# A change to a kernel

A Trainium2 kernel in raw Bass. Each change is traced through the code before it is run; then its result is given, and at the end why.

## The inputs

From the reference program:

~~~python
D_MODEL = 1024
BATCH = 1
SEQ = 512
DEPTH = 2
N_MIXERS = 2
N_CONV_LAYERS = (DEPTH + 1) // 2
N_ATTN_LAYERS = DEPTH // 2
CONV_WIDTH = 3
N_HEADS = 16
HEAD_DIM = D_MODEL // N_HEADS
GRID_W = 64
WIN_H_MAX = 8
WIN_W = 16
D_FF = 4 * D_MODEL
NORM_EPS = 1e-6
kernel_name = "hybrid_shortconv_natten2d_encoder"
_drawn_inputs = setup_inputs
def setup_inputs(seed: int = 0) -> dict:
    key = jax.random.key(seed)
    ks = jax.random.split(key, 16)
    d = D_MODEL
    f32 = jnp.float32
    nrm = lambda k, shp, s: jax.random.normal(k, shp, f32) * s
    return {
        "x": nrm(ks[0], (BATCH, SEQ, d), 1.0),
        "norm_mix": 1.0 + nrm(ks[1], (DEPTH, d), 0.05),
        "conv_w_in": nrm(ks[2], (N_CONV_LAYERS, d, 3 * d), d ** -0.5),
        "conv_w": nrm(ks[3], (N_CONV_LAYERS, CONV_WIDTH, d), CONV_WIDTH ** -0.5),
        "conv_w_out": nrm(ks[4], (N_CONV_LAYERS, d, d), d ** -0.5),
        "attn_w_qkv": nrm(ks[5], (N_ATTN_LAYERS, d, 3 * d), d ** -0.5),
        "attn_rpb": nrm(ks[6], (N_ATTN_LAYERS, N_HEADS, 2 * WIN_H_MAX - 1, 2 * WIN_W - 1), 0.5),
        "attn_w_o": nrm(ks[7], (N_ATTN_LAYERS, d, d), d ** -0.5),
        "norm_mlp": 1.0 + nrm(ks[8], (DEPTH, d), 0.05),
        "mlp_w_up": nrm(ks[9], (DEPTH, d, D_FF), d ** -0.5),
        "mlp_w_down": nrm(ks[10], (DEPTH, D_FF, d), D_FF ** -0.5),
        "norm_final": 1.0 + nrm(ks[11], (d,), 0.05),
    }
def setup_inputs(seed=0):
    import zlib
    import numpy as np
    out = dict(_drawn_inputs(seed))
    spreads = {}
    factors = {}
    for name, (base, spread) in spreads.items():
        noise = np.random.default_rng([zlib.crc32(name.encode()), seed]).standard_normal(out[name].shape)
        drawn = base * np.exp(spread * noise) if base else spread * noise
        out[name] = __import__('jax').numpy.asarray(drawn.astype(out[name].dtype))
    for name, factor in factors.items():
        out[name] = (out[name] * factor).astype(out[name].dtype)
    return out
~~~

## The kernel

This version passes the check below. Parts that the changes do not touch are left out, as marked.

~~~python
import concourse.bass as bass
from concourse import mybir
from contextlib import ExitStack
P = 128
D = 1024
SEQ = 512
KT = D // P
HEADS = 16
HD = D // HEADS
ROWS, GW, WIN = 8, 64, 16
CHUNKS = 4
EPS = 1e-6
MLP_UNITS = 22 + 28 * (CHUNKS - 1)
W_CV = 0
W_B = 16
W_OUT = 24
W_MLP0 = 38
W_V = W_MLP0 + MLP_UNITS
W_QK = W_V + 14
W_WO = W_QK + 16
W_MLP1 = W_WO + 14
W_END = W_MLP1 + MLP_UNITS
SLOTS = 4
X_SLOTS = 4
NORMAL = ("P1", "P2", "P6", "P5", "P7", "P3", "P4")
# ... lines 26 to 33 stand in the diff
N_SECOND = 1 + 2 * CHUNKS
ENDS = (0, CHUNKS, 2 * CHUNKS)
STARTS = (0, 1, CHUNKS + 1)
BY_UNIT = (0, 1, CHUNKS + 1)
FIRST_BANK = {"P1": 0, "P6": 0, "P7": 0, "P4": 0, "P5": 2, "P3": 2, "P2": 4}
UP_BANK = {"P1": 6, "P6": 6, "P7": 6, "P4": 6, "P5": 2, "P3": 2, "P2": 0}
X_SLOT_OF = {"P1": 0, "P2": 1, "P6": 2, "P5": 3}
TARGET = {"P1": (0, 0), "P2": (0, 0), "P6": (0, 1), "P5": (1, 1), "P7": (1, 1), "P3": (0, 1), "P4": (1, 0)}
# ... lines 42 to 60 left out
Y_ROLES = ("Y11", "Y12", "Y21", "Y22")
# ... lines 62 to 104 left out
def qk_unit(j, i):
    return W_QK + 2 * j + i if j else W_V + 4 + i
# ... lines 107 to 136 left out
def encoder(nc, x, x_tok, wave, weights, blocks, sevens, small, gains, rpb, out):
# ... lines 138 to 140 left out
    with ctx:
        def sb(name, shape, dt=f32):
            return ctx.enter_context(nc.sbuf_tensor(name, shape, dt))
        def sem(name):
            return ctx.enter_context(nc.semaphore(name))
        xs = sb("xs", [P, 4, D])
        a_h = sb("a_h", [P, KT, SEQ], f32r)
        a_l = sb("a_l", [P, KT, SEQ], f32r)
        with nc.sbuf_tensor("raw", [P, 6 * D], f32) as raw_all:
            pass
# ... lines 151 to 156 stand in the diff
        gb = sb("gb", [P, D])
        ones = sb("ones", [P, P])
        ident = sb("ident", [P, P])
# ... lines 160 to 165 left out
        def stage(k):
            return raw_all[:, 4 * P * k:4 * P * (k + 1)].rearrange("p (s n) -> p s n", s=4)
# ... lines 168 to 172 left out
        S1 = big[:, 4096:5120].rearrange("p (k t) -> p k t", k=4)
        S2 = big[:, 5120:6144].rearrange("p (k t) -> p k t", k=4)
# ... lines 175 to 177 left out
        def block4(ap):
            return ap.rearrange("p (k t) -> p k t", k=4)
# ... lines 180 to 197 left out
        masked = big[:, 4096:4096 + 2 * BIAS_W]
        sqx = xs.rearrange("p t (a n) -> p (t a) n", a=2)
        xn = [big[:, 4096:5120], big[:, 5120:6144], big[:, 0:1024], big[:, 1024:2048]]
        v_tile = [big[:, 6144 + D * t:6144 + D * (t + 1)] for t in range(4)]
        v_shift = [big[:, 10240 + D * s:10240 + D * (s + 1)] for s in range(4)]
        V_AT = [(v_tile[0], v_tile[1]), (v_shift[0], v_shift[1]), (v_shift[1], v_shift[2]),
                (v_shift[2], v_shift[3])]
        q_h, q_l, k_h, k_l = (sx[:, 4096 + 512 * i:4608 + 512 * i] for i in range(4))
        prob = [big[:, 15360 + PROB_W * n:15360 + PROB_W * (n + 1)] for n in range(2)]
        probT = [big[:, 4096 + D * n:4096 + D * (n + 1)] for n in range(2)]
        head_bias = [big[:, 2 * BIAS_W * n:2 * BIAS_W * (n + 1)].rearrange("p (h k) -> p h k", h=2) for n in range(2)]
        BIAS_AT = [0, 8 * 24, 8 * 24, 8 * 55]
        h_h = hx[:, 0:4096].rearrange("p (k t) -> p k t", k=KT)
        h_l = hx[:, 4096:8192].rearrange("p (k t) -> p k t", k=KT)
# ... lines 212 to 220 stand in the diff
            return (a_l if low else a_h)[:, k:k + 4, t:t + 256]
        def v_part(name, low):
            if name in ("P1", "P2", "P4"):
                return x_quarter({"P1": "X11", "P2": "X12", "P4": "X22"}[name], low)
            at = 2 * D * {"P5": 0, "P6": 1, "P7": 2, "P3": 3}[name] + D * low
            return block4(hx[:, at:at + D])
        def v_out(half, f):
            return big[:, 6144 + 2048 * half:8192 + 2048 * half].rearrange("p (t n) -> p t n", t=2)[:, :, 512 * f:512 * f + 512]
        def s_part(name, low):
            k, t = {"S1": (0, 0), "S2": (4, 0), "S4": (0, 256)}[name]
            return (a_l if low else a_h)[:, k:k + 4, t:t + 256]
        def wo_part(name, low):
            if name in ("P5", "P6", "P3"):
                return s_part({"P5": "S1", "P6": "S2", "P3": "S4"}[name], low)
# ... lines 235 to 245 left out
        def up_pair(name):
            return block4(banks[:, 512 * UP_BANK[name]:512 * UP_BANK[name] + 1024])
        score, tposed, attn_out = [bank[2:4], [bank[1], bank[7]]], bank[4:6], bank[6]
        attn_last = bank[7]
        sums, spread = bank[7][:, 0:4], bank[6]
# ... lines 251 to 256 stand in the diff
            return banks[:, b:b + 1024].rearrange("p (t n) -> p t n", t=2)
        def q_bank(j):
            return 0 if j else 2
# ... lines 260 to 272 left out
        t_dram = [nc.dram_tensor(f"t_sums{i}", [4, P, 2 * D + 16], f32, kind="Internal").ap()[:, :, 0:2 * D] for i in range(2)]
# ... lines 274 to 278 left out
        gb_in = sem("gb_in")
        y_first = {role: sem(f"{role}_first") for role in Y_ROLES}
        y_in = {role: sem(f"{role}_in") for role in Y_ROLES}
        t3_in = sem("t3_in")
        t4_in = sem("t4_in")
        v_in = sem("v_in")
        rows_in = sem("rows_in")
        masked_out = sem("masked_out")
        tiles_in = sem("tiles_in")
        bias_in = [sem(f"bias_in{n}") for n in range(2)]
        stored = sem("stored")
# ... lines 290 to 302 left out
        taken = sem("taken")
# ... lines 304 to 335 left out
        tr_done = sem("tr_done")
# ... lines 337 to 341 left out
        banks_zero = sem("banks_zero")
# ... lines 343 to 357 left out
        s3_hi = sem("s3_hi")
        s3_lo = sem("s3_lo")
# ... lines 360 to 366 stand in the diff
        t_made = [sem(f"t_made{i}") for i in range(2)]
        v_copy = sem("v_copy")
        v_add = sem("v_add")
        v_sum = sem("v_sum")
        v_hi = sem("v_hi")
        v_lo = sem("v_lo")
# ... lines 373 to 377 left out
        def loaded(q, role):
            return (y_in[role], 16 * q) if q else (y_first[role], 16)
        def source(w):
# ... lines 381 to 386 left out
            role, there, count = {"P1": ("Y11", *loaded(q, "Y11")), "P2": ("Y21", *loaded(q, "Y21")),
# ... lines 388 to 405 left out
        def _(sp):
            sp.dma_start(par[:], small).then_inc(par_in, 16)
            for k in range(KT):
                sp.dma_start(xT[:, k, :], x[k]).then_inc(x_in[k], 16)
                if k:
                    sp.dma_start(raw_all[:, 4 * P * k:4 * P * (k + 1)], wave[k]).then_inc(first_in[k], 16)
# ... lines 412 to 419 left out
            def load_ring(first, last):
                for r in range(first, last):
                    sp.wait_ge(w_split, UNIT_OF_RING[r - 4] + 1)
                    if UNIT_OF_RING[r] in (W_V, W_WO):
                        sp.wait_ge(t_made[0 if UNIT_OF_RING[r] == W_V else 1], 16 * 4)
                    sp.dma_start(raw_all[:, D * (r % 4):D * (r % 4 + 1)], ring_source(r)).then_inc(raw_in[r % 4], 16)
# ... lines 426 to 429 left out
            def load_matrix(q, roles=LOAD_ORDER):
                before = {at: role for role, at in ROOMS[q - 1].items()}
                for role in roles:
                    was = before[ROOMS[q][role]]
                    if q == SEQ_ATTN:
                        sp.wait_ge(pv_done, 2 * KT)
                        sp.wait_ge(s_lo["S4"], 2)
# ... lines 437 to 445 left out
                    sp.dma_start(room[ROOMS[q][role]], blocks[q, Y_ROLES.index(role)]).then_inc(y_in[role], 16)
# ... lines 447 to 470 left out
        def _(pool):
            def add_sums(q):
                at = ROOMS[q]
                pool.wait_ge(t_sum, 2 * q + 2)
                pool.wait_ge(w_split, part_end(q, "P1"))
                pool.dma_start(room[at["Y11"]], room[at["T2"]], accum_op=ALU.add).then_inc(t3_in, 16)
                pool.wait_ge(w_split, part_end(q, "P2"))
                pool.dma_start(room[at["Y21"]], room[at["T2"]], accum_op=ALU.add).then_inc(t4_in, 16)
            def load_bias(j):
                if j > 1:
                    pool.wait_ge(s_free, 2 * (j - 1))
                pool.dma_start(head_bias[j % 2], bias_dram[:, 2 * j:2 * j + 2, :]).then_inc(bias_in[j % 2], 16)
# ... lines 483 to 495 left out
                pool.dma_start(bias_dram[:, 2 * j:2 * j + 2, :], masked.rearrange("p (h k) -> p h k", h=2)
                               ).then_inc(masked_out, 16)
# ... lines 498 to 503 stand in the diff
                for blk in (0, 1, 3):
                    col = WIN * blk + c
                    start = min(max(col - WIN // 2, 0), GW - WIN)
                    at, first = start - KEYS[blk][0], start - col + WIN - 1
# ... lines 508 to 557 stand in the diff
            last = N_SECOND - 1
            pool.wait_ge(gb_in, 16)
            pool.wait_ge(xb_lo, 7 * by_block(last) + 7)
            for t in range(2):
                pool.wait_ge(adds, adds_after(last, "P2") - 1 + t)
                pool.tensor_tensor(xg[t][:, 0:512], xs[:, t, 0:512], gb[:, 0:512], ALU.mult).then_inc(xg_ready, 1)
            pool.wait_ge(adds, adds_after(last, "P3"))
# ... lines 565 to 571 left out
        def _(pe):
# ... lines 573 to 576 left out
            def unit(w, b, half=None, ready=None, ks=range(KT)):
                wh, wl = first_form(wh_all, w), first_form(wl_all, w)
                cols = slice(0, SEQ) if half is None else slice(256 * half, 256 * half + 256)
                pe.wait_ge(w_split, w + 1)
                for k in ks:
                    if ready is not None:
                        pe.wait_ge(a_ready, ready + max(k + 1, 2))
                    last = three(bank[b][:, cols], wh[:, k, :], wl[:, k, :], a_h[:, k, cols], a_l[:, k, cols],
                                 k == 0, k == KT - 1, half is not None)
                if half != 0 and KT - 1 in ks:
                    last.then_inc(unit_done, 1)
            def transposes(n, half):
                for t in range(2):
                    pe.wait_ge(xn_odd if t else xn_even, 2 * (n - 1) + half + 1)
                    for k in range(KT):
# ... lines 592 to 594 left out
                        if t and k % 2:
                            last.then_inc(tr_done, 1)
            def second(tc):
                order = order_of(tc)
                for pos, name in enumerate(order):
# ... lines 600 to 619 left out
                    if name == "P4":
                        pe.wait_ge(adds, adds_after(tc, "P3" if tc in ENDS else "P7"))
# ... lines 622 to 652 left out
            def up_seven(n, c):
# ... lines 654 to 656 left out
                for pos, name in enumerate(order):
# ... lines 658 to 664 left out
                    if name in IN_ORDER:
                        pe.wait_ge(in_lo, 4 * n + IN_ORDER.index(name) + 1)
# ... lines 667 to 703 left out
            def v_blocks(name, ks):
                xh, xl = v_part(name, False), v_part(name, True)
                for k in ks:
                    w = W_V + V_UNIT[name] + k // 2
                    wh, wl = second_form(wh_all, w), second_form(wl_all, w)
                    pe.wait_ge(w_split, w + 1)
                    for t in range(2):
                        last = three(bank[V_BANK[name] + t][:], xh[:, k, P * t:P * t + P], xl[:, k, P * t:P * t + P],
                                     wh[:, k % 2, :], wl[:, k % 2, :], k == 0 and name in ("P1", "P2", "P4", "P5"), k == 3, True)
                    if k % 2:
                        last.then_inc(unit_done, 1)
# ... lines 715 to 720 stand in the diff
                for n, b in enumerate(HALVES[half]):
                    c0, nk = KEYS[b]
                    keys = slice(ROWS * c0, ROWS * (c0 + nk))
                    for q, k in ((q_h, k_h), (q_h, k_l), (q_l, k_h)):
                        for par_ in range(2):
                            rows = slice(HD * par_, HD * par_ + HD)
# ... lines 727 to 729 left out
            def prob_transposes(half, j):
                if j == 0:
                    pe.wait_ge(banks_zero, 2)
# ... lines 733 to 735 left out
                for par_ in range(2):
                    for n, b in enumerate(HALVES[half]):
                        at = prob_at(half, par_, n).start
                        for c, (_, width) in enumerate(CHUNKS_OF[b]):
                            t = 2 * n + c
                            last = nc.tensor.transpose(tposed[par_][0:width, P * t:P * t + P],
                                                       prob[half][:, at + P * c:at + P * c + width], ident[:])
                last.then_inc(t_done, 1)
            def values(half, j):
                pe.wait_ge(pt_ready, 2 * j + (half + 1))
                pe.wait_ge(pt_ready_o, 2 * j + (half + 1))
                if half == 0:
                    if j <= 4:
                        pe.wait_ge(hh_hi, j)
                    else:
                        pe.wait_ge(attn_free, j - 4)
                    pe.wait_ge(shift_zero, 1)
                    pe.wait_ge(v_in, 16 * 7 * (1 if j < 4 else 2))
                for n, b in enumerate(HALVES[half]):
                    for c in range(2):
                        for par_ in range(2):
                            rows = slice(HD * par_, HD * par_ + HD)
                            feats = slice(P * j + HD * par_, P * j + HD * par_ + HD)
# ... lines 759 to 811 left out
            for w in range(5, W_OUT):
                if w < 20:
                    pe.wait_ge(taken, w - 3)
                else:
                    pe.wait_ge(h_ready, w - 19)
                unit(w, w % 4)
# ... lines 818 to 820 left out
            v_blocks("P1", range(4))
            pe.wait_ge(a_ready, a_place(2, 0) + KT)
            v_blocks("P2", range(2))
            transposes(2, 1)
            v_blocks("P2", range(2, 4))
# ... lines 826 to 852 stand in the diff
                prob_transposes(1, j)
                values(0, j)
# ... lines 855 to 878 left out
            pe.wait_ge(s_lo["S2"], 2)
            o_blocks("P6", range(4))
            pe.wait_ge(s_lo["S1"], 2)
# ... lines 882 to 886 left out
            pe.wait_ge(s_lo["S4"], 2)
# ... lines 888 to 897 left out
        def _(act):
            def hi(w):
# ... lines 900 to 904 left out
                nc.scalar.activation(wh_all[:, w % SLOTS, :], src, ACT.Copy).then_inc(w_hi, 1)
            def x_first(tc, m):
# ... lines 907 to 909 left out
                nc.scalar.activation(x_part(tc, m // 4, False)[:, m % 4, :], hraw[:, m, 0:256], ACT.Copy).then_inc(x_hi, 1)
            def x_sums(tc, k):
# ... lines 912 to 914 left out
                nc.scalar.activation(x_part(tc, pos_of(tc, "P6"), False)[:, k, :], S2[:, k, :], ACT.Copy).then_inc(x_hi, 1)
                nc.scalar.activation(x_part(tc, pos_of(tc, "P5"), False)[:, k, :], S1[:, k, :], ACT.Copy).then_inc(x_hi, 1)
            def x_rest(tc, pos):
# ... lines 918 to 920 left out
                nc.scalar.activation(x_part(tc, pos, False), src, ACT.Copy).then_inc(x_hi, 1)
# ... lines 922 to 930 left out
            def normalised(n, t):
                act.wait_ge(rms_ready, 2 * (n - 1) + t // 2 + 1)
                nc.scalar.activation(xn[t], xs[:, t, :], ACT.Copy, scale=nrm[:, 5, t:t + 1]).then_inc(xn_even, 1)
# ... lines 934 to 938 left out
            def last_result(t):
                act.wait_ge(xw_ready, t + 1)
                act.wait_ge(rms_ready, 8 + t)
                nc.scalar.activation(xn[2 + t][:, 512:D], xw[t], ACT.Copy, scale=nrm[:, 5, 2 + t:3 + t]).then_inc(out_act, 1)
            def a_round(n, half):
                at = slice(256 * half, 256 * half + 256)
                for k in range(KT):
                    act.wait_ge(tr_done, 8 * (n - 1) + 4 * half + k // 2 + 1)
                    src = bank[norm_banks(n, half)[k // 2]][:, 256 * (k % 2):256 * (k % 2) + 256]
                    nc.scalar.activation(a_h[:, k, at], src, ACT.Copy, scale=gain(n, k)).then_inc(a_hi, 1)
            def x_block(tc, name):
                pos = pos_of(tc, name)
                if name in ("P5", "P6", "P7", "P3"):
                    act.wait_ge(sb_ready, 4 * by_block(tc) + {"P5": 1, "P7": 2, "P6": 3, "P3": 4}[name])
                else:
                    act.wait_ge(xb_ready, 4 * by_block(tc) + {"P4": 1, "P1": 2, "P2": 4}[name])
                if name != "P4" and pos >= 3:
                    act.wait_ge(unit_done, product_end(tc, pos - 3))
                nc.scalar.activation(x_part(tc, pos, False), block_source(tc, pos), ACT.Copy).then_inc(xb_hi, 1)
            def in_round(n, i):
                act.wait_ge(in_sum, 4 * n + i + 1)
                act.wait_ge(t_stored, 16 * 2)
                nc.scalar.activation(u_part(IN_ORDER[i], False), sum_raw[(1, 0, 1, 0)[i]], ACT.Copy).then_inc(in_hi, 1)
# ... lines 962 to 965 left out
            def up_seven(n, c):
                tb, tc = 3 * n + c - 1, 1 + CHUNKS * n + c
                first = MATRIX[7 * n + 2 * c][0]
                for pos in range(7):
# ... lines 970 to 974 left out
                    if pos == 0:
                        nc.scalar.activation(X_BLOCK["X22"], up_pair("P1"), ACT.Copy).then_inc(up_copy, 1)
# ... lines 977 to 980 left out
                    elif pos == 2:
                        nc.scalar.activation(X_BLOCK["X21"], up_pair("P6"), ACT.Copy).then_inc(up_copy, 1)
                    elif pos == 3:
                        nc.scalar.activation(X_BLOCK["X11"], up_pair("P5"), ACT.Copy).then_inc(up_copy, 1)
# ... lines 985 to 991 left out
                        act.wait_ge(c_sum, 3 * tb + 3)
                        relu_square(tb, 2, X_BLOCK["X21"], X_BLOCK["X21"])
# ... lines 994 to 1002 stand in the diff
                for pos in range(7 if n is None else 5):
                    for u in range(2):
# ... lines 1005 to 1012 stand in the diff
                        if pos < 2:
                            x_rest(tc, pos + 4)
# ... lines 1015 to 1021 left out
                act.wait_ge(adds, adds_after(tc, "P3"))
# ... lines 1023 to 1028 left out
                else:
                    act.wait_ge(xg_ready, 3)
                    act.wait_ge(rms_ready, 7)
                    nc.scalar.activation(xn[1], xg[1], ACT.Copy, scale=nrm[:, 5, 1:2]).then_inc(out_act, 1)
# ... lines 1033 to 1039 left out
                for t in range(2):
                    act.wait_ge(adds, adds_after(tc, "P7") + t + 1)
                    squares(n, 2 + t, 0)
                    if n == 4:
                        last_root(t)
                        if t == 0:
                            act.wait_ge(xg_ready, 4)
                            nc.scalar.activation(xn[0], xg[0], ACT.Copy, scale=nrm[:, 5, 0:1]).then_inc(out_act, 1)
# ... lines 1048 to 1059 left out
            def mlp(n):
                tc = 1 + CHUNKS * n
                for m in range(KT):
# ... lines 1063 to 1065 left out
                    hi(w + 4)
                    act.wait_ge(relu_done, 8 * n + m + 1)
                    nc.scalar.activation(hraw[:, m, :], hraw[:, m, :], ACT.Square).then_inc(h_ready, 1)
# ... lines 1069 to 1076 stand in the diff
                for c in range(1, CHUNKS):
                    up_seven(n, c)
                    second(tc + c)
            act.dma_start(raw_all[:, 0:4 * P], wave[0]).then_inc(first_in[0], 16)
            act.wait_ge(const_ready, 1)
            nc.scalar.activation(tok[:, 4, :], ones[:, 0:4], ACT.Copy)
            act.wait_ge(first_in[0], 16)
            nc.scalar.activation(wave_h[:, :, 0, :], stage(0), ACT.Copy).then_inc(piece_hi, 1)
            act.wait_ge(par_in, 16)
            for k in range(KT):
                act.wait_ge(x_in[k], 16)
                nc.scalar.activation(a_h[:, k, :], xT[:, k, :], ACT.Copy, scale=gain(0, k)).then_inc(a_hi, 1)
                if k:
                    act.wait_ge(first_in[k], 16)
                    nc.scalar.activation(wave_h[:, :, k, :], stage(k), ACT.Copy).then_inc(piece_hi if k < 4 else w_hi, 1)
# ... lines 1092 to 1094 left out
            nc.scalar.activation(wh_all[:, 0, 0:512], raw_all[:, 0:512], ACT.Copy).then_inc(half_hi, 1)
            act.wait_ge(var_ready, 1)
            nc.scalar.activation(tok[:, 1, :], tok[:, 0, :], ACT.Sqrt).then_inc(std_ready, 1)
            act.wait_ge(unit_done, 1)
# ... lines 1099 to 1111 stand in the diff
                act.wait_ge(unit_done, qk_unit(j, 0) + 1)
                nc.scalar.activation(q_h, bank[q_bank(j)][:], ACT.Copy, scale=HD ** -0.5).then_inc(qk_hi, 1)
            def round_k(j):
                act.wait_ge(unit_done, qk_unit(j, 1) + 1)
                nc.scalar.activation(k_h, bank[k_bank(j)][:], ACT.Copy).then_inc(qk_hi, 1)
            def v_got(name, half, f):
                act.wait_ge(unit_done, W_V + V_UNIT[name] + 2)
# ... lines 1119 to 1125 stand in the diff
            hi(W_V + 6)
            hi(W_V + 7)
            v_round(0)
# ... lines 1129 to 1146 left out
            for j in range(KT):
# ... lines 1148 to 1156 left out
                def evacuate(half):
                    act.wait_ge(t_done, 2 * j + (half + 1))
                    nc.scalar.activation(probT[half][:, 0:512], tposed[0][:], ACT.Copy).then_inc(pt_ready, 1)
                def s3_round(k):
                    act.wait_ge(s3_ready, k + 1)
                    nc.scalar.activation(h_h[:, k, 0:256], s3_room[:, k, :], ACT.Copy).then_inc(s3_hi, 1)
                def s_round(name, ks):
                    nc.scalar.activation(s_part(name, False)[:, ks, :], s_raw[name][:, ks, :], ACT.Copy).then_inc(s_hi[name], 1)
# ... lines 1165 to 1170 left out
                hi(W_QK + 2 * j + 6)
# ... lines 1172 to 1174 left out
                round_k(j + 1)
                evacuate(1)
                hi(W_QK + 2 * j + 7)
                act.wait_ge(pv_done, 2 * j + 2)
                if j < 4:
                    nc.scalar.activation(h_raw[:, j, :], attn_out[:], ACT.Copy).then_inc(raw_h, 1)
                    nc.scalar.activation(h_h[:, j, 256:512], attn_out[:, 256:512], ACT.Copy).then_inc(hh_hi, 1)
                else:
                    nc.scalar.activation(h_h[:, j, :], attn_out[:], ACT.Copy).then_inc(hh_hi, 1)
            hi(W_WO + 4)
            act.wait_ge(attn_free, 3)
            act.wait_ge(unit_done, W_WO)
            s_round("S2", slice(0, 3))
            evacuate(0)
            hi(W_WO + 5)
            s_round("S1", slice(0, 3))
            s_round("S4", slice(0, 3))
# ... lines 1192 to 1195 left out
            nc.scalar.activation(h_h[:, KT - 1, 0:256], attn_out[:, 0:256], ACT.Copy).then_inc(hh_hi, 1)
# ... lines 1197 to 1201 left out
            nc.scalar.activation(h_h[:, KT - 1, 256:512], attn_last[:, 256:512], ACT.Copy).then_inc(hh_hi, 1)
# ... lines 1203 to 1227 left out
        def _(dve):
# ... lines 1229 to 1233 left out
            def lo(w):
# ... lines 1235 to 1239 left out
                nc.vector.tensor_tensor(wl_all[:, s, :], src, wh_all[:, s, :].bitcast(f32), ALU.subtract).then_inc(w_split, 1)
            def rest(tc, pos, ks, src, count):
                dve.wait_ge(x_hi, 19 * by_unit(tc) + count)
                nc.vector.tensor_tensor(x_part(tc, pos, True)[:, ks, :], src,
                                        x_part(tc, pos, False)[:, ks, :].bitcast(f32), ALU.subtract).then_inc(x_lo, 1)
# ... lines 1245 to 1251 left out
            def sums_of_x(tc, m):
# ... lines 1253 to 1256 left out
                nc.vector.tensor_tensor(S1[:, k, :], hraw[:, k, right], hraw[:, m, right], ALU.add).then_inc(chain, 1)
# ... lines 1258 to 1260 left out
                nc.vector.tensor_tensor(S2[:, k, :], hraw[:, k, left], S1[:, k, :], ALU.subtract).then_inc(chain, 1)
                nc.vector.tensor_tensor(hraw[:, k, right], hraw[:, k, right], hraw[:, k, left], ALU.subtract)
                dve.wait_ge(chain, steps[0])
                nc.vector.tensor_tensor(hraw[:, m, left], hraw[:, m, left], S2[:, k, :], ALU.add).then_inc(s_ready, 1)
# ... lines 1265 to 1269 left out
            def sums_of_y(q, i):
                at = ROOMS[q]
                if i == 0:
                    dve.wait_ge(*loaded(q, "Y12"))
                    dve.wait_ge(*loaded(q, "Y11"))
                    nc.vector.tensor_tensor(room[at["Y12"]], room[at["Y12"]], room[at["Y11"]], ALU.subtract).then_inc(t_sum, 1)
                else:
                    dve.wait_ge(*loaded(q, "Y22"))
                    if q:
                        dve.wait_ge(w_split, part_end(q - 1, "P4" if q in (1, SEQ_ATTN) else "P3"))
                    dve.wait_ge(t_sum, 2 * q + 1)
                    nc.vector.tensor_tensor(room[at["T2"]], room[at["Y12"]], room[at["Y22"]], ALU.subtract).then_inc(t_sum, 1)
# ... lines 1282 to 1284 left out
            def in_sums(n, i):
# ... lines 1286 to 1291 left out
                    link(nc.vector.tensor_tensor(t0, t0, u_part("P1", False).bitcast(f32), ALU.subtract))
                elif i == 2:
                    nc.vector.tensor_tensor(t0, t0, u_part("P1", True).bitcast(f32), ALU.subtract).then_inc(in_sum, 1)
# ... lines 1295 to 1297 left out
                elif i == 4:
                    nc.vector.tensor_tensor(t1, t0, t1, ALU.subtract).then_inc(in_sum, 1)
# ... lines 1300 to 1304 left out
            def in_rest(n, i):
                dve.wait_ge(in_hi, 4 * n + i + 1)
                nc.vector.tensor_tensor(u_part(IN_ORDER[i], True), sum_raw[(1, 0, 1, 0)[i]],
                                        u_part(IN_ORDER[i], False).bitcast(f32), ALU.subtract).then_inc(in_lo, 1)
# ... lines 1309 to 1312 left out
            def x_block(tc, name):
                pos = pos_of(tc, name)
                dve.wait_ge(xb_hi, 7 * by_block(tc) + block_count(tc, name))
                nc.vector.tensor_tensor(x_part(tc, pos, True), block_source(tc, pos), x_part(tc, pos, False).bitcast(f32),
                                        ALU.subtract).then_inc(xb_lo, 1)
            def s_block(tc, i):
# ... lines 1319 to 1323 left out
                elif i == 1:
                    nc.vector.tensor_tensor(x21, x21, x11, ALU.subtract).then_inc(sb_ready, 1)
                elif i == 2:
                    dve.wait_ge(sb_ready, 4 * tb + 1)
                    nc.vector.tensor_tensor(x11, x11, x22, ALU.subtract).then_inc(sb_ready, 1)
# ... lines 1329 to 1359 left out
            def add(index, t, f, b):
                if index > 1:
                    dve.wait_ge(adds, index - 1)
# ... lines 1363 to 1416 left out
            def a_rest(n, half):
                at = slice(256 * half, 256 * half + 256)
                for k in range(KT):
                    dve.wait_ge(a_hi, a_place(n, half) + (k | 1) + 1)
                    src = bank[norm_banks(n, half)[k // 2]][:, 256 * (k % 2):256 * (k % 2) + 256]
                    nc.vector.scalar_tensor_tensor(out=a_l[:, k, at], in0=src, scalar=gain(n, k),
                                                   in1=a_h[:, k, at].bitcast(f32), op0=ALU.mult,
                                                   op1=ALU.subtract).then_inc(a_ready, 1)
# ... lines 1425 to 1514 left out
            def scaled(w, b, dst):
                dve.wait_ge(unit_done, w + 1)
                nc.vector.tensor_tensor(dst, bank[b][:], rstd, ALU.mult).then_inc(taken, 1)
# ... lines 1518 to 1526 left out
            for k in range(KT):
                dve.wait_ge(a_hi, k + 1)
                nc.vector.scalar_tensor_tensor(out=a_l[:, k, :], in0=xT[:, k, :], scalar=gain(0, k),
                                               in1=a_h[:, k, :].bitcast(f32), op0=ALU.mult,
                                               op1=ALU.subtract).then_inc(a_ready, 1)
# ... lines 1532 to 1558 left out
            nc.vector.tensor_tensor(wl_all[:, 0, 512:1024], raw_all[:, 512:1024], wh_all[:, 0, 512:1024].bitcast(f32),
                                    ALU.subtract).then_inc(w_split, 1)
# ... lines 1561 to 1564 left out
            for m in range(KT):
# ... lines 1566 to 1576 left out
                dve.wait_ge(taken, w + 2)
# ... lines 1578 to 1603 left out
            def soft_scores(half, j):
                done = 2 * j + (half + 1)
                dve.wait_ge(s_done, done)
                dve.wait_ge(bias_in[j % 2], 16 * (j // 2 + 1))
                nc.vector.memset(stat[:, half, 2, :], 0.0)
                for par_ in range(2):
                    for n, b in enumerate(HALVES[half]):
                        q = 2 * par_ + n
                        last = nc.vector.tensor_tensor_reduce(
                            out=prob[half][:, prob_at(half, par_, n)], in0=score[half][par_][:, score_at(half, n)],
                            in1=head_bias[j % 2][:, par_, BIAS_AT[b]:BIAS_AT[b] + ROWS * KEYS[b][1]],
                            scale=1.0, scalar=-3e38, op0=ALU.add, op1=ALU.max,
                            accum_out=stat[:, half, 0, q:q + 1])
                last.then_inc(s_free, 1)
                dve.wait_ge(s_free, done)
                nc.vector.tensor_scalar(stat[:, half, 1, :], stat[:, half, 0, :], -1.0, None,
                                        ALU.mult).then_inc(neg_ready, 1)
            def normalise(half, j):
                done = 2 * j + (half + 1)
                dve.wait_ge(exp_done, done)
                nc.vector.reciprocal(stat[:, half, 3, :], stat[:, half, 2, :]).then_inc(inv_ready, 1)
                dve.wait_ge(inv_ready, done)
                for par_ in range(2):
                    for n in range(2):
                        t = prob[half][:, prob_at(half, par_, n)]
                        q = 2 * par_ + n
                        last = nc.vector.tensor_scalar(t, t, stat[:, half, 3, q:q + 1], None, ALU.mult)
                last.then_inc(p_ready, 1)
            def evacuate(half, j):
                dve.wait_ge(t_done, 2 * j + (half + 1))
                nc.vector.tensor_copy(probT[half][:, 512:1024], tposed[1][:]).then_inc(pt_ready_o, 1)
            def take_q(j):
                dve.wait_ge(qk_hi, 2 * j + 1)
                nc.vector.scalar_tensor_tensor(out=q_l, in0=bank[q_bank(j)][:], scalar=HD ** -0.5, in1=q_h.bitcast(f32),
                                               op0=ALU.mult, op1=ALU.subtract).then_inc(taken, 1)
            def take_k(j):
                dve.wait_ge(qk_hi, 2 * j + 2)
                nc.vector.tensor_tensor(k_l, bank[k_bank(j)][:], k_h.bitcast(f32), ALU.subtract).then_inc(taken, 1)
            def v_plus(name, half, f, count):
                dve.wait_ge(unit_done, W_V + V_UNIT[name] + 2)
                dve.wait_ge(v_copy, count)
                dst = v_out(half, f)
                nc.vector.tensor_tensor(dst, v_pair(name), dst, ALU.add).then_inc(v_add, 1)
            def x_raw(i, name):
                link(nc.vector.tensor_tensor(v_raw[i], x_quarter(name, False).bitcast(f32),
# ... lines 1649 to 1656 stand in the diff
            x_raw(0, "X21")
            x_raw(1, "X22")
            nc.vector.tensor_tensor(v_raw[1], v_raw[0], v_raw[1], ALU.add).then_inc(v_sum, 1)
            lo(W_V + 6)
            v_plus("P2", 0, 0, 1)
            v_rest(0)
            lo(W_V + 7)
            x_raw(2, "X11")
            take_q(0)
            dve.wait_ge(v_lo, 1)
# ... lines 1667 to 1693 stand in the diff
                                        ALU.subtract).then_inc(hh_lo, 1)
            def s1_sum(k):
                link(nc.vector.tensor_tensor(s_raw["S1"][:, k, :], attn_out[:, 0:256], s_raw["S1"][:, k, :], ALU.add))
            def s2_sum(k):
                return nc.vector.tensor_tensor(s_raw["S2"][:, k, :], s_raw["S2"][:, k, :], s_raw["S1"][:, k, :], ALU.subtract)
            def s4_sum(k):
                dve.wait_ge(s3_lo, k + 1)
                src = attn_last if k == 3 else attn_out
                nc.vector.tensor_tensor(s_raw["S4"][:, k, :], src[:, 256:512], s_raw["S2"][:, k, :],
                                        ALU.add).then_inc(attn_free, 1)
            def s_rest(name, ks):
                dve.wait_ge(s_hi[name], 1 if ks.start == 0 else 2)
                nc.vector.tensor_tensor(s_part(name, True)[:, ks, :], s_raw[name][:, ks, :],
                                        s_part(name, False)[:, ks, :].bitcast(f32), ALU.subtract).then_inc(s_lo[name], 1)
            def s3_rest(k):
                dve.wait_ge(s3_hi, k + 1)
                nc.vector.tensor_tensor(h_l[:, k, 0:256], s3_room[:, k, :], h_h[:, k, 0:256].bitcast(f32),
                                        ALU.subtract).then_inc(s3_lo, 1)
            def input_sums(j):
                if j < 4:
                    dve.wait_ge(raw_h, j + 1)
                    nc.vector.tensor_tensor(s3_room[:, j, :], h_raw[:, j, 0:256], h_raw[:, j, 256:512],
                                            ALU.subtract).then_inc(s3_ready, 1)
                    dve.wait_ge(hh_hi, j + 1)
                    nc.vector.tensor_tensor(h_l[:, j, 256:512], h_raw[:, j, 256:512], h_h[:, j, 256:512].bitcast(f32),
                                            ALU.subtract).then_inc(hh_lo, 1)
                else:
                    h_rest(j, slice(0, 512))
                    s1_sum(j - 4)
                    link(s2_sum(j - 4))
# ... lines 1724 to 1732 stand in the diff
                if j:
                    input_sums(j - 1)
                normalise(1, j)
                take_q(j + 1)
                lo(W_QK + 2 * j + 6)
# ... lines 1738 to 1742 left out
            soft_scores(0, j)
            soft_scores(1, j)
            normalise(0, j)
# ... lines 1746 to 1861 left out
~~~

## The check

Each version is built for the chip and then run in the instruction-level simulator with its race detector on. The run must end, and the outputs must be finite and agree with the reference within bounds. A version can fail by a data race, a semaphore race, a deadlock, NaN or inf, wrong values, a read of memory that it has not written, or a refusal by the build. The simulator fills memory that was never written with NaN and refuses most reads of bytes that still belong to an earlier tile.

## Change 1, to the kernel above

~~~diff
--- before.py
+++ after.py
@@ -26,8 +26,8 @@
 LAST = ("P1", "P2", "P5", "P6", "P3", "P7", "P4")
 INNER = ("P1", "P5", "P6", "P2", "P7", "P3", "P4")
 INNER_LAST = ("P1", "P5", "P6", "P2", "P3", "P7", "P4")
-V_UNIT = {"P1": 0, "P2": 2, "P4": 6, "P5": 8, "P6": 10, "P7": 12, "P3": 14}
-V_BANK = {"P1": 4, "P6": 4, "P7": 4, "P2": 6, "P5": 6, "P3": 6, "P4": 0}
+V_UNIT = {"P1": 0, "P2": 2, "P4": 6, "P5": 8, "P6": 10, "P3": 12, "P7": 14}
+V_BANK = {"P1": 6, "P6": 6, "P7": 6, "P2": 4, "P5": 2, "P3": 2, "P4": 0}
 WO_ORDER = ("P1", "P7", "P4", "P6", "P5", "P2", "P3")
 PART = {"P1": "Y11", "P7": "T3", "P4": "T4", "P6": "T2", "P5": "T1", "P2": "Y21", "P3": "Y22"}
 WO_BANK = {"P1": (0, 2), "P6": (0, 2), "P7": (3, 1), "P4": (3, 1), "P5": (7, 4), "P3": (7, 4), "P2": (5, 6)}
@@ -151,6 +151,8 @@
         sx = sb("sx", [P, 6 * D], f32r)
         wh_all = sb("w_h", [P, SLOTS, D], f32r)
         wl_all = sb("w_l", [P, SLOTS, D], f32r)
+        with nc.sbuf_tensor("early", [P, 8 * D], f32) as early:
+            pass
         hx = sb("hx", [P, 8 * D], f32r)
         big = sb("big", [P, 18 * D])
         par = sb("par", [P, 8 * KT])
@@ -212,9 +214,9 @@
         h_raw = big[:, 8192:10240].rearrange("p (k t) -> p k t", k=4)
         s_raw = {"S1": h_raw[:, :, 0:256], "S2": h_raw[:, :, 256:512], "S4": block4(big[:, 14336:15360])}
         s3_room = s_raw["S4"]
-        negated = raw_all[:, 4 * D:6 * D]
-        v_raw = [block4(big[:, 14336 + D * i:15360 + D * i]) for i in range(3)]
-        V_SUM = {"S1": v_raw[1], "S2": v_raw[1], "S3": v_raw[0], "S4": v_raw[2]}
+        negated = [raw_all[:, 4 * D:6 * D]] + [early[:, 2 * D * i:2 * D * i + 2 * D] for i in (1, 2, 3)]
+        v_raw = [block4(big[:, 14336 + D * i:15360 + D * i]) for i in range(4)]
+        V_SUM = {"S1": v_raw[1], "S2": v_raw[1], "S3": v_raw[0], "S4": v_raw[3]}
         V_X = {"X11": (0, 0), "X12": (4, 0), "X21": (0, 256), "X22": (4, 256)}
         def x_quarter(name, low):
             k, t = V_X[name]
@@ -251,6 +253,8 @@
         def norm_banks(n, half):
             if n == 3:
                 return [(0, 2, 3, 1), (4, 5, 6, 7)][half]
+            if n == 2:
+                return [(6, 7, 4, 5), (2, 3, 0, 1)][half]
             return [(4, 5, 6, 7), (2, 3, 0, 1)][half]
         def v_pair(name):
             b = 512 * V_BANK[name]
@@ -360,7 +364,7 @@
         s2_last = sem("s2_last")
         s_hi = {name: sem(f"{name}_hi") for name in ("S1", "S2", "S4")}
         s_lo = {name: sem(f"{name}_lo") for name in ("S1", "S2", "S4")}
-        seven_in = sem("seven_in")
+        seven_in = [sem(f"seven_in{i}") for i in range(4)]
         negatives = sem("negatives")
         t_copied = sem("t_copied")
         t_stored = sem("t_stored")
@@ -498,6 +502,12 @@
             for role in LOAD_ORDER:
                 pool.dma_start(room[ROOMS[0][role]], blocks[0, Y_ROLES.index(role)]).then_inc(y_first[role], 16)
             pool.dma_start(gb[:], gains).then_inc(gb_in, 16)
+            for i in range(2):
+                for u, role in enumerate(("Y11", "Y22")):
+                    pool.dma_start(negated[2 * i + u], sevens[i, Y_ROLES.index(role)]).then_inc(seven_in[2 * i + u], 16)
+            for i in range(2):
+                for t, role in ((0, "Y12"), (2, "Y11"), (3, "Y21")):
+                    pool.dma_start(t_dram[i][t], sevens[i, Y_ROLES.index(role)]).then_inc(t_copied, 16)
             pool.wait_ge(rows_in, 16 * ROWS)
             pool.wait_ge(masked_out, 16 * KT)
             for c in range(WIN):
@@ -508,50 +518,37 @@
                     dst = bias_dram[8 * c:8 * c + 8, :, BIAS_AT[blk] + 8 * at:BIAS_AT[blk] + 8 * at + 128]
                     src = rows_dram[:, :, first:first + WIN, :].rearrange("h r c k -> r h (c k)")
                     pool.dma_start(dst, src).then_inc(tiles_in, 16)
-            def negative_in(i, role):
-                pool.dma_start(negated, sevens[i, Y_ROLES.index(role)]).then_inc(seven_in, 16)
-            def t1_made(i):
-                pool.wait_ge(negatives, 2 * i + 1)
-                pool.dma_start(t_dram[i][0], negated, accum_op=ALU.add).then_inc(t_made[i], 16)
+            pool.wait_ge(negatives, 4)
+            for i in range(2):
+                pool.dma_start(t_dram[i][1], negated[2 * i + 1]).then_inc(t_stored, 16)
+            pool.wait_ge(t_copied, 16 * 6)
+            for i in range(2):
+                pool.dma_start(t_dram[i][0], negated[2 * i], accum_op=ALU.add).then_inc(t_made[i], 16)
+            pool.wait_ge(t_stored, 16 * 2)
+            for i in range(2):
                 pool.wait_ge(t_made[i], 16)
-            def t2_made(i):
-                pool.wait_ge(negatives, 2 * i + 2)
-                pool.dma_start(t_dram[i][1], negated).then_inc(t_stored, 16)
-                pool.wait_ge(t_stored, 16 * (i + 1))
                 pool.dma_start(t_dram[i][1], t_dram[i][0], accum_op=ALU.add).then_inc(t_made[i], 16)
-            def t34_made(i):
+            add_sums(0)
+            for i in range(2):
                 pool.wait_ge(t_made[i], 16 * 2)
                 for t in (2, 3):
                     pool.dma_start(t_dram[i][t], t_dram[i][1], accum_op=ALU.add).then_inc(t_made[i], 16)
-            negative_in(0, "Y11")
-            for i in range(2):
-                for t, role in ((0, "Y12"), (2, "Y11"), (3, "Y21")):
-                    pool.dma_start(t_dram[i][t], sevens[i, Y_ROLES.index(role)]).then_inc(t_copied, 16)
-            pool.wait_ge(t_copied, 16 * 6)
-            t1_made(0)
-            negative_in(0, "Y22")
-            t2_made(0)
-            negative_in(1, "Y11")
-            t34_made(0)
-            add_sums(0)
-            t1_made(1)
-            negative_in(1, "Y22")
-            t2_made(1)
-            t34_made(1)
             for q in range(1, SEQ_ATTN):
                 add_sums(q)
             pool.wait_ge(w_split, second_first(CHUNKS) + 14)
             pool.memset(v_shift[3][HD:P, :], 0.0).then_inc(shift_zero, 1)
+            pool.wait_ge(tiles_in, 16 * 3 * WIN)
+            pool.wait_ge(tr_done, 16)
+            load_bias(0)
+            load_bias(1)
+            pool.wait_ge(v_add, 4)
             for half in range(2):
-                pool.wait_ge(v_add, 3 + half)
                 f = slice(512 * half, 512 * half + 512)
                 for s in range(4):
                     if s:
                         pool.dma_start(v_shift[s - 1][HD:P, f], v_tile[s][0:HD, f]).then_inc(v_in, 16)
                     pool.dma_start(v_shift[s][0:HD, f], v_tile[s][HD:P, f]).then_inc(v_in, 16)
-            pool.wait_ge(tiles_in, 16 * 3 * WIN)
-            pool.wait_ge(tr_done, 16)
-            for j in range(KT):
+            for j in range(2, KT):
                 load_bias(j)
             for q in range(SEQ_ATTN, N_MATRIX):
                 add_sums(q)
@@ -715,6 +712,8 @@
             def scores(half, j):
                 if half == 0:
                     pe.wait_ge(taken, 16 + 2 * (j + 1))
+                    if j == 0:
+                        pe.wait_ge(v_add, 2)
                 elif j == 0:
                     pe.wait_ge(v_add, 4)
                 pe.wait_ge(s_free, 2 * j)
@@ -826,27 +825,27 @@
             unit(qk_unit(0, 0), q_bank(0), ready=a_place(2, 1))
             unit(qk_unit(0, 1), k_bank(0))
             v_blocks("P4", range(4))
-            pe.wait_ge(v_add, 1)
+            pe.wait_ge(taken, 16 + 2)
             pe.wait_ge(v_lo, 1)
             v_blocks("P5", range(4))
             pe.wait_ge(v_copy, 1)
             pe.wait_ge(v_lo, 2)
             v_blocks("P6", range(4))
+            pe.wait_ge(v_copy, 3)
+            pe.wait_ge(v_lo, 3)
+            v_blocks("P3", range(4))
             pe.wait_ge(v_copy, 4)
-            pe.wait_ge(v_lo, 3)
+            pe.wait_ge(v_lo, 4)
             v_blocks("P7", range(4))
-            pe.wait_ge(v_copy, 3)
-            pe.wait_ge(v_lo, 4)
-            v_blocks("P3", range(4))
             for j in range(KT - 1):
                 scores(0, j)
                 if j == 0:
                     pe.wait_ge(v_copy, 2)
-                    unit(qk_unit(1, 0), q_bank(1), ks=range(2))
+                    unit(qk_unit(1, 0), q_bank(1), ks=range(6))
                 scores(1, j)
                 if j:
                     pe.wait_ge(taken, 16 + 2 * j + 1)
-                unit(W_QK + 2 * j + 2, q_bank(j + 1), ks=range(0 if j else 2, KT))
+                unit(W_QK + 2 * j + 2, q_bank(j + 1), ks=range(0 if j else 6, KT))
                 prob_transposes(0, j)
                 pe.wait_ge(s_free, 2 * j + 2)
                 unit(W_QK + 2 * j + 3, k_bank(j + 1))
@@ -994,9 +993,6 @@
                     else:
                         relu_square(tb, 3, up_pair("P4"), X_BLOCK["X12"])
                         x_block(tc, "P6")
-            def negate(i):
-                act.wait_ge(seven_in, 16 * (i + 1))
-                nc.scalar.activation(negated, negated, ACT.Copy, scale=-1.0).then_inc(negatives, 1)
             def second(tc):
                 first, n = second_first(tc), {0: 1, CHUNKS: 2, 2 * CHUNKS: 4}.get(tc)
                 order = order_of(tc)
@@ -1005,8 +1001,6 @@
                         hi(first + 2 * pos + u + 4)
                         if (pos, u) == (0, 0) and tc in BY_UNIT:
                             x_sums(tc, 3)
-                    if tc == 0 and pos == 2:
-                        negate(2)
                     if tc in BY_UNIT:
                         if tc and pos == 4:
                             in_round((tc - 1) // CHUNKS, 2)
@@ -1069,8 +1063,6 @@
                     x_first(tc, m)
                     if m > 4:
                         x_sums(tc, m - 5)
-                    if n == 0 and m == 1:
-                        negate(3)
                     if m in (5, 6):
                         in_round(n, m - 5)
                 second(tc)
@@ -1099,13 +1091,19 @@
             nc.scalar.activation(wh_all[:, 0, 512:1024], raw_all[:, 512:1024], ACT.Copy).then_inc(w_hi, 1)
             for w in range(5, W_B + 4):
                 hi(w)
+                if w >= W_B:
+                    act.wait_ge(seven_in[w - W_B], 16)
+                    t = negated[w - W_B]
+                    nc.scalar.activation(t, t, ACT.Copy, scale=-1.0).then_inc(negatives, 1)
             for m in range(KT):
                 hi(W_B + m + 4)
+                if m == 4:
+                    act.wait_ge(t_stored, 16 * 2)
+                    act.wait_ge(t_made[0], 16)
+                    act.wait_ge(t_made[1], 16)
                 x_first(0, m)
                 if m > 4:
                     x_sums(0, m - 5)
-                if m in (0, 4):
-                    negate(m // 4)
             second(0)
             mlp(0)
             def round_q(j):
@@ -1119,7 +1117,7 @@
                 nc.scalar.activation(v_out(half, f), v_pair(name), ACT.Copy).then_inc(v_copy, 1)
             def v_round(i):
                 act.wait_ge(v_sum, i + 1)
-                nc.scalar.activation(v_part(("P5", "P6", "P7", "P3")[i], False), V_SUM[("S1", "S2", "S3", "S4")[i]],
+                nc.scalar.activation(v_part(("P5", "P6", "P3", "P7")[i], False), V_SUM[("S1", "S2", "S4", "S3")[i]],
                                      ACT.Copy).then_inc(v_hi, 1)
             hi(W_V + 5)
             v_got("P1", 0, 0)
@@ -1649,8 +1647,8 @@
                                              x_quarter(name, True).bitcast(f32), ALU.add))
             def v_rest(i):
                 dve.wait_ge(v_hi, i + 1)
-                name = ("P5", "P6", "P7", "P3")[i]
-                nc.vector.tensor_tensor(v_part(name, True), V_SUM[("S1", "S2", "S3", "S4")[i]],
+                name = ("P5", "P6", "P3", "P7")[i]
+                nc.vector.tensor_tensor(v_part(name, True), V_SUM[("S1", "S2", "S4", "S3")[i]],
                                         v_part(name, False).bitcast(f32), ALU.subtract).then_inc(v_lo, 1)
             lo(W_V + 5)
             dve.wait_ge(a_ready, a_place(2, 1) + KT)
@@ -1667,27 +1665,25 @@
             nc.vector.tensor_tensor(v_raw[1], v_raw[2], v_raw[1], ALU.subtract).then_inc(v_sum, 1)
             lo(W_V + 8)
             take_k(0)
-            nc.vector.tensor_tensor(v_raw[0], v_raw[0], v_raw[2], ALU.subtract).then_inc(v_sum, 1)
+            x_raw(3, "X12")
             lo(W_V + 9)
             v_rest(1)
-            dve.wait_ge(v_sum, 3)
-            x_raw(2, "X12")
+            dve.wait_ge(v_sum, 2)
+            nc.vector.tensor_tensor(v_raw[3], v_raw[3], v_raw[1], ALU.add).then_inc(v_sum, 1)
             lo(W_V + 10)
-            nc.vector.tensor_tensor(v_raw[2], v_raw[2], v_raw[1], ALU.add).then_inc(v_sum, 1)
+            nc.vector.tensor_tensor(v_raw[0], v_raw[0], v_raw[2], ALU.subtract).then_inc(v_sum, 1)
             lo(W_V + 11)
+            dve.wait_ge(v_add, 1)
+            for b in tposed:
+                nc.vector.memset(b[:], 0.0).then_inc(banks_zero, 1)
             v_rest(2)
             lo(W_V + 12)
             v_rest(3)
             for w in range(W_V + 13, W_V + 16):
                 lo(w)
-            v_plus("P7", 1, 1, 3)
-            v_plus("P7", 1, 0, 3)
-            dve.wait_ge(v_add, 3)
-            for b in tposed:
-                nc.vector.memset(b[:], 0.0).then_inc(banks_zero, 1)
+            v_plus("P3", 0, 1, 4)
             lo(W_V + 16)
             lo(W_V + 17)
-            v_plus("P3", 0, 1, 4)
             def h_rest(j, at, src=attn_out):
                 dve.wait_ge(hh_hi, j + 1 + at.start // 256)
                 nc.vector.tensor_tensor(h_l[:, j, at], src[:, at], h_h[:, j, at].bitcast(f32),
@@ -1724,9 +1720,14 @@
                     s4_sum(j - 4)
             for j in range(KT - 1):
                 soft_scores(0, j)
-                soft_scores(1, j)
-                normalise(0, j)
-                if j == 0:
+                if j:
+                    soft_scores(1, j)
+                    normalise(0, j)
+                else:
+                    v_plus("P7", 1, 0, 4)
+                    v_plus("P7", 1, 1, 4)
+                    normalise(0, j)
+                    soft_scores(1, j)
                     lo(W_QK + 4)
                 lo(W_QK + 2 * j + 5)
                 evacuate(0, j)
~~~

### Trace

1. The hunks, in order.
 - `V_UNIT` swaps P3 (now 12) and P7 (now 14). `V_BANK` becomes P1/P6/P7 6, P2 4, P5/P3 2, P4 0.
 - `early` is allocated and released before `hx`, so it aliases `hx`.
 - `negated` becomes four buffers, `v_raw` gains a fourth quarter, and S4 moves to `v_raw[3]`.
 - `norm_banks(2)` reorders half 0 to (6,7,4,5). `seven_in` becomes four semaphores.
 - Pool: sevens load early, the T chain is regrouped, `add_sums(0)` moves, and `load_bias(0)` and `load_bias(1)` move ahead of a single `v_add` 4 wait.
 - PE: new waits on `taken` and `v_add`, P3 before P7, `ks` split at 6.
 - ACT: `negate` is removed, negations run at w=16..19, and waits are added at m=4.
 - ACT and DVE: the v_round/v_rest order becomes P5, P6, P3, P7. The bank memset moves, and the P7 additions move into trip j=0.

2. Space and shapes. `early` is 8*D fp32 columns, the size of `hx`, and is released at once, so nothing grows. `negated[1..3]` are `early` columns 2048:4096, 4096:6144 and 6144:8192, each [P, 2D] like the old buffer. `v_raw[3]` is big[17408:18432], ending exactly at 18*D = 18432.

3. Can the early loads collide in `hx`? Judging by `X_SLOT_OF`, x slots are 2048 columns each, so slots 1, 2 and 3 lie on `negated[1..3]`; the layout itself is left out. ACT's `x_first(0, m)` for m=0..3 writes position 0. Before m=4 it runs `act.wait_ge(t_stored, 16 * 2)`, then `t_made[0]` and `t_made[1]` at 16.
 - `negated[1]` and `negated[3]` are read by the two stores that raise `t_stored`; `negated[2]` by the first `t_made[1]` DMA; `negated[0]` by the first `t_made[0]` DMA.
 - Every reader is therefore complete before position 1 is written. `x_sums` starts at m=5, and DVE's low halves follow `x_hi`.
 - Any use of `hx` before unit 16 would be in left-out lines; none is printed.

4. Do the T sums still see settled bytes? Each `seven_in[k]` has one DMA, and ACT negates `negated[k]` after it. Pool waits for `negatives` 4, then stores [1] of both matrices. It waits for `t_copied` 96 (six DMAs) before accumulating into [0]. It then waits for `t_stored` 32 and `t_made[i]` 16 before adding [0] into [1], and for 32 before adding [1] into [2] and [3]. The Trainium skill demands a full completion wait before a DMA touches bytes that an earlier DMA writes, and each step has one. The last count is 64, which `load_ring` awaits.

5. Can this hang? Pool needs four negations, at the end of ACT's w loop; ACT's m=4 needs only Pool lines before `add_sums(0)`. `add_sums(0)` needs `w_split` from `second(0)`, which follows ACT's m=4 and does not need [2] or [3]. No cycle is printed.

6. Do the bank changes agree? Half 0 of norm 2 still uses banks 4..7; only the order changes. P1 formerly used the banks of k=0..3 (4,5) and now uses 6,7, again those of k=0..3. P2 uses 4,5, the banks of k=4..7, after `a_ready` reaches `a_place(2, 0) + KT`. Transposes, `a_round` and `a_rest` all index the same function.

7. P5 moves to banks 2,3, where `q_bank(0)` is 2. `k_bank` is left out, but P4 takes 0,1 straight after the k unit. PE now waits for `taken` 18: 16 earlier, `take_q(0)` 17, `take_k(0)` 18. Both takes wait for `qk_hi`, so ACT's reads are finished too. DVE reaches `take_k(0)` after `lo(W_V + 8)`, whose slot was used by unit W_V+4, so P5 is not needed for it.

8. `v_copy` numbering: the old waits (P7 into quadrant 1,1 at 3, P3 into 0,1 at 4, P1 at 1, q unit at 2) fix P1=1, P4=2, P5=3, P6=4. P6 onto bank 6 waits for 1; P3 onto P5's bank waits for 3; P7 onto P6's bank waits for 4. The start flag is set for P1, P2, P4 and P5, so the accumulating products continue their groups.

9. Operand sums. `v_sum` 1 is S1, 2 is S2, 3 is `v_raw[3] + v_raw[1]` = S4, 4 is `v_raw[0] - v_raw[2]` = S3. `v_round(2)` takes S4 into P3 and `v_round(3)` S3 into P7; `v_rest` and the PE waits `v_lo` 3 and 4 match. `dve.wait_ge(v_sum, 2)` covers the read of `v_raw[1]`, and `x_raw` goes through `link`. `v_raw[0]` is altered after `v_rest(0)`, and S1 lies in `v_raw[1]`, so S1's lifetime is not involved.
 ACT's interleaving of `v_round(2)` with `hi(W_V + 9)` is left out. `v_sum` 3 now comes after `lo(W_V + 9)`, so an early `v_round(2)` would hang; the printed lines do not show one.

10. Unit order: P3 finishes at `unit_done` W_V+14 and P7 at W_V+16, matching `V_UNIT + 2`. The weight source of those units is left out; the dictionary itself was reordered, so a derived table would follow it.

11. Is `banks_zero` safe with `v_add` 1? Banks 4,5 held P2, whose only reader is `v_plus("P2", ...)`, DVE's own first `v_add`. No product after P2 writes there. `prob_transposes` waits for `banks_zero` 2.

12. First attention trip. `v_add` counts P2=1, P3=2, P7=3 and 4. `scores(0,0)` writes banks 2,3 after `v_add` 2, so P3 has been read. The q unit runs k=0..5 into bank 0 after `v_copy` 2, and its weight is ready from `lo(W_V + 16)`. `scores(1,0)` writes 1 and 7 after `v_add` 4, then k=6,7 finish bank 0, which nothing cleared between.

13. Does DVE's j=0 order close a cycle? `soft_scores(0,0)` needs scores and `bias_in[0]`, then both P7 additions give `v_add` 4, then `normalise(0,0)` needs `exp_done` 1, then `soft_scores(1,0)`. Pool awaits `v_add` 4 only after `load_bias(0)` and `load_bias(1)`, and those need just `tiles_in` and `tr_done` 16. Had the biases stayed behind that wait this would stick; their new place opens it. `load_bias(2)` waits for `s_free` 2, later. PE's `s_free` 2 wait follows `prob_transposes(0,0)`, needing `p_ready` 1, which DVE has already given.

14. `prob` overlaps `v_raw`. DVE writes it after `v_rest(3)`, which waited for ACT's `v_hi` 4. The shift copies read all `v_out` quadrants after `v_add` 4, so both halves are complete.

15. Weighing. No printed line fails. The riskiest access is the early loads into bytes that become x slots, closed by the three ACT waits at m=4; the next is the bias against `v_add` 4, closed by Pool's order. What remains is early use of `hx`, ACT's `v_round` placement and the ring source, all in left-out lines. The forecast is a pass.

Verdict before the run: it passes the check (chance of passing: 77 in 100).

### Result

The version failed with a semaphore race.

~~~text
SemaphoreRace: PE (I-4154) waits for semaphore $133 v_in >= 112, which can be met by Pool (I-547) (incremented it to 16), Pool (I-548) (incremented it to 32), Pool (I-549) (incremented it to 48), Pool (I-550) (incremented it to 64), Pool (I-551) (incremented it to 80), Pool (I-552) (incremented it to 96), Pool (I-553) (incremented it to 112) and also by Pool (I-554) (incremented it to 128), Pool (I-555) (incremented it to 144), Pool (I-556) (incremented it to 160), Pool (I-557) (incremented it to 176), Pool (I-558) (incremented it to 192), Pool (I-559) (incremented it to 208), Pool (I-560) (incremented it to 224): on hardware the wait may pass after either.
~~~

## Trying a fix

PE waits in `values(0, 0)` for `v_in` 112; Pool issues fourteen shift copies of 16 each, and I-547 to I-553 and I-554 to I-560 are the two halves. Nothing orders the second seven after the first or after this wait. Formerly `load_bias(0)` followed all fourteen on Pool, so `bias_in[0]`, awaited before these probabilities, likely placed them ahead of the wait. Change 1 moved it in front of them; step 13 approved that move for `v_add` alone. The same loss uncovers `h_raw[:, 1, :]`, big[8704:9216]: it is the second half of `v_tile[2]`, still a copy's source when ACT writes it in trip 1. A wait between the halves would mend only the count. Asking for 224 in every trip counts all copies, and `pv_done` carries that order to ACT.

~~~diff
--- before.py
+++ after.py
@@ -750,5 +750,5 @@
                         pe.wait_ge(attn_free, j - 4)
                     pe.wait_ge(shift_zero, 1)
-                    pe.wait_ge(v_in, 16 * 7 * (1 if j < 4 else 2))
+                    pe.wait_ge(v_in, 16 * 7 * 2)
                 for n, b in enumerate(HALVES[half]):
                     for c in range(2):
~~~

The count 224 is reached only when all fourteen copies have ended, so no uncounted increment remains, and ACT's writes to `h_raw` follow through `pv_done`. The copies need only `v_add` 4 and the two early bias loads, none of which needs `values(0, 0)`, so no cycle is added. The risk is another access that leaned on the old place of the bias loads, or a left-out use of `v_in`. A pass is likelier than not. Chance of passing: 83 in 100.

The patched version passed the check.

The pass confirms that waiting for 224 removes the race. It does not prove the `h_raw` hazard, which no run tested alone, and the patched version was not run on a chip. The patch cures the fault but adds order: trips 0 to 3 of `values` read only what the first seven copies write, yet they wait for all fourteen, as the old place of the bias loads likely made them do. A semaphore per half, with ACT waiting for the second half before its `h_raw` write in trip 1, would order less. That `pv_done` carries the order to ACT rests on its increment in `values`, which is in left-out lines.

## Why change 1 failed

The Trainium skill's DMA page gives the rule: while DMAs in flight share a semaphore, a count short of their total does not tell which has landed. Such a count is still safe where each increment that it leaves out is ordered after the wait or after the increments that it counts; here the second seven are ordered after neither. By that page a SWDGE increment comes from all 16 engines, each after that engine's earlier writes, which is likely how the old bias wait protected these lines. For `h_raw` the rule is that a copy's source stays untouched until the copy completes. On hardware the results could be wrong: PE may read stale `v_shift`.

The trace in hindsight. Step 13 approved the moved biases, "their new place opens it", testing only for deadlock; what their old place had ordered was not asked. Step 14 said "The shift copies read all `v_out` quadrants after `v_add` 4, so both halves are complete", which covers the copies' sources, never their completion or the wait that consumes it.

Listing who waits for `bias_in`, and then who waits for `v_in` at less than its total, would have shown the loss. The deleted `pool.wait_ge(v_add, 3 + half)` was not the protection: `v_add` says nothing of a copy's completion.

Step 14 also stopped at `prob`: `h_raw` overlapping `v_tile[2]` and `v_tile[3]` went unchecked, a hazard that the patched version also closes. Step 15's "No printed line fails" was false, because the printed wait for `v_in` fails. Its claim that what remains is all in left-out lines was false for the same reason.

To carry over. When a DMA whose completion others await is moved ahead of DMAs on the same queue, list which of those DMAs its wait used to show as complete, and recount every semaphore that several of those DMAs share.
